# A change to a kernel

A Trainium2 kernel in Tile. Each change is traced through the code before it is run; then its result is given, and at the end why.

## The inputs

From the reference program:

~~~python
D_MODEL = 2048
BATCH = 1
SEQ = 256
DEPTH = 1
N_META = 16
D_MIX = 2 * D_MODEL
D_CONV = D_MIX // 2
CONV_GROUPS = 16
SHORT_CONV_W = 3
D_SSM = D_MIX - D_CONV
SSM_HEAD_DIM = 64
SSM_HEADS = D_SSM // SSM_HEAD_DIM
SSM_GROUPS = 8
SSM_HEADS_PER_GROUP = SSM_HEADS // SSM_GROUPS
SSM_STATE = 128
SSM_CONV_W = 4
CHUNK = 128
SSD_FRONT_PAD = CHUNK - N_META
D_XBC = D_SSM + 2 * SSM_GROUPS * SSM_STATE
D_IN_PROJ = 3 * D_CONV + D_SSM + D_XBC + SSM_HEADS
D_FF = 4 * D_MODEL
EPS = 1e-6
DT_MIN = 1e-3
DT_MAX = 1e-1
kernel_name = "hymba_shortconv_ssd_hybrid_layer"
_first_inputs = setup_inputs
_narrow_inputs = setup_inputs
~~~

The reference program's inputs, by name, type and shape:

~~~text
x: float32 [1, 256, 2048]
meta_tokens: float32 [16, 2048]
w_in: float32 [1, 2048, 12320]
short_conv_w: float32 [1, 3, 2048]
conv_norm_g: float32 [1, 2048]
ssm_conv_w: float32 [1, 4, 4096]
ssm_conv_b: float32 [1, 4096]
dt_bias: float32 [1, 32]
a_log: float32 [1, 32]
d_skip: float32 [1, 32]
ssm_norm_g: float32 [1, 2048]
w_out: float32 [1, 4096, 2048]
pre_mix_g: float32 [1, 2048]
post_mix_g: float32 [1, 2048]
pre_mlp_g: float32 [1, 2048]
post_mlp_g: float32 [1, 2048]
w_ff1: float32 [1, 2048, 8192]
w_ff2: float32 [1, 8192, 2048]
~~~

## The kernel

This version passes the check below. Parts that the changes do not touch are left out, as marked.

~~~python
from contextlib import ExitStack
import numpy as np
import concourse.bass as bass
import concourse.tile as tile
from concourse import mybir
from concourse._compat import with_exitstack
F32 = mybir.dt.float32
F32R = mybir.dt.float32r
AF = mybir.ActivationFunctionType
ALU = mybir.AluOpType
AX = mybir.AxisListType
P = 128
D = 2048
SEQ = 256
META = 16
T = SEQ + META
KD = D // P
DFF = 4 * D
NFF = DFF // P
NCONV = 16
TCARGS = dict(schedule_with_timeline_sim=True)
NGRP = 8
EPS = 1e-6
O_B, O_C, O_V, O_Z, O_X = 0, 2048, 4096, 6144, 8192
O_SB, O_SC, O_DT = 10240, 11264, 12288
V_G0, V_GCN, V_GSN, V_SCW, V_CW, V_CB, V_DSK, V_DTB, V_AL = (
    0, 16, 32, 48, 96, 224, 256, 272, 273)
NV = 274
C_ID, C_MASK, C_REP, C_SEL, C_M4, C_HOT, C_NS = (
    0, 128, 256, 384, 392, 396, 402)
NCST = 786
def bc(ap, axis, shape):
    return ap.unsqueeze(axis).broadcast_to(shape)
@with_exitstack
def hymba_layer(ctx: ExitStack, tc: tile.TileContext, ht, x, meta, vec, cst, g1, g2, g3,
                w_in, w_out, w_ff1, w_ff2, out):
    nc = tc.nc
    PSUM = bass.MemoryType.PSUM
    mm = nc.tensor.matmul
    tr = nc.tensor.transpose
    stt = nc.vector.scalar_tensor_tensor
    ts = nc.vector.tensor_scalar
    mul = nc.vector.tensor_mul
    act = nc.scalar.activation
    const = ctx.enter_context(tc.tile_pool(name="const", bufs=1))
    ring = ctx.enter_context(tc.tile_pool(name="ring", bufs=3))
    yctx = ctx.enter_context(ExitStack())
    nrm = yctx.enter_context(tc.tile_pool(name="nrm", bufs=1, side="right"))
    pm = ctx.enter_context(tc.tile_pool(name="pm", bufs=4, space=PSUM))
    pa = ctx.enter_context(tc.tile_pool(name="pa", bufs=3, space=PSUM))
    pn = ctx.enter_context(tc.tile_pool(name="pn", bufs=1, space=PSUM))
    def banks(i):
        if i % 2 == 0:
            return [pm.tile([P, 512], F32, tag="mm", name="mm") for _ in range(4)]
        return ([pa.tile([P, 512], F32, tag="aux", name="mm") for _ in range(3)]
                + [pn.tile([P, 512], F32, tag="n", name="mm")])
    def auxbank():
        return pa.tile([P, 512], F32, tag="aux", name="aux")
    def rsqrt(r, v, t):
        act(t, v, AF.Sqrt)
        nc.vector.reciprocal(r, t)
        stt(t, r, -0.5, v, op0=ALU.mult, op1=ALU.mult)
        mul(t, t, r)
        stt(r, t, 1.5, r, op0=ALU.add, op1=ALU.mult)
    aux, clock = [], [0]
    def later(delay, fn):
        aux.append((clock[0] + delay, fn))
    def chain(steps):
        if steps:
            (delay, fn), rest = steps[0], steps[1:]
            def run():
                fn()
                chain(rest)
            later(delay, run)
    def pump():
        clock[0] += 1
        due = [a for a in aux if a[0] <= clock[0]]
        if due:
            first = min(due, key=lambda a: a[0])
            aux.remove(first)
            first[1]()
    def drain():
        while aux:
            pump()
    def kp(w, k0, nk, c0, n):
        return w[k0 * P:(k0 + nk) * P, c0:c0 + n].rearrange("(k p) n -> p k n", p=P)
    groups = []
# ... lines 88 to 90 left out
    pieces = []
# ... lines 92 to 99 left out
    k_out = [2 * (8 * half + 2 * q + i) for q in range(4) for half in range(2) for i in range(2)]
    k_ff = list(range(0, NFF, 2))
    base_out = len(pieces)
    pieces += [(2, [(0, 1024, kp(w_out, k, 2, 1024 * h, 1024))]) for h in range(2) for k in k_out]
    base_ff1 = len(pieces)
    pieces += [(4, [(0, 512, kp(w_ff1, 4 * j, 4, 512 * n, 512))]) for n in range(16) for j in range(4)]
    base_ff2 = len(pieces)
    pieces += [(2, [(0, 1024, kp(w_ff2, k, 2, 1024 * h, 1024))]) for h in range(2) for k in k_ff]
    parts = {}
    def fetch(i):
        nk = pieces[i][0]
        got = []
        for t, d, n in (("raw", F32, 3), ("wh", F32R, 3), ("wl", F32R, 2)):
            if i == base_ff1 - 1 and t != "raw":
                pool, n = last, 1
            elif t == "wl" and i >= base_out + 2 and i % 3 == (1 if i < base_ff1 else 2):
                pool, n = wl3, 1
            else:
                pool = ring
            tile_ = pool.tile([P, 2048], d, tag=t, name=t, bufs=n)
            got.append(tile_.rearrange("p (k n) -> p k n", k=nk))
        return got
    def rows_in(i, raw, ks):
        for lo, hi, src in pieces[i][1]:
            nc.sync.dma_start(raw[:, ks, lo:hi], src[:, ks])
    def halve(raw, wh, wl, ks):
        nc.scalar.copy(wh[:, ks], raw[:, ks])
        nc.vector.tensor_sub(wl[:, ks], raw[:, ks], wh[:, ks])
    def load(i):
        if i >= len(pieces) or i in parts:
            return
        nk = pieces[i][0]
        raw, wh, wl = fetch(i)
        rows_in(i, raw, slice(0, nk))
        step = 1 if base_ff1 < i < base_ff1 + 3 else nk // 2
        for k in range(0, nk, step):
            halve(raw, wh, wl, slice(k, k + step))
        parts[i] = (wh, wl)
    def piece(i):
        for d in range(3):
            load(i + d)
        return parts[i]
    vec_sb = const.tile([P, NV], F32, name="vec_sb")
    cst_sb = const.tile([P, NCST], F32, name="cst_sb")
    ident = cst_sb[:, C_ID:C_ID + P]
    ones = const.tile([P, P], F32, name="ones")
    nc.vector.memset(ones, 1.0)
    nsel = nrm.tile([P, 6, 64], F32R, name="nsel")
    hot = nrm.tile([P, 6, P], F32R, name="hot")
    rhl = nrm.tile([P, SEQ], F32R, name="rhl")
    def vcol(i):
        return vec_sb[:, i:i + 1]
    ybuf = yctx.enter_context(tc.tile_pool(name="ybuf", bufs=1, side="right"))
    yt = [ybuf.tile([P, 2, SEQ], F32, tag=f"y{i}", name=f"y{i}") for i in range(16)]
    def scratch(tag, dtype=F32):
        t = nrm.tile([P, 2, SEQ], dtype, tag=tag, name=tag)
        return t.rearrange("p a b -> p (a b)")
    quarters = {}
    def sumsq(q, y2, rows):
# ... lines 159 to 165 left out
        def products():
            if q not in quarters:
                quarters[q] = [pn.tile([P, 512], F32, tag="n", name="nps"), 0]
            ps, n = quarters[q]
            for t, row in enumerate(rows):
                for s_ in (sqh, sql):
                    mm(ps[:64, :SEQ], lhsT=nsel[:, row], rhs=s_[:, t * SEQ:(t + 1) * SEQ],
                       start=(n == 0), stop=(n == 11))
                    n += 1
            quarters[q][1] = n
            if n == 12:
                norm_rows(q)
                chain([(8 if i == 0 else 1, lambda i=i: norm_apply(q, i)) for i in range(4)])
        later(5, products)
    def norm_rows(q):
        ps = quarters[q][0]
        v = scratch("nv")[:64, :SEQ]
        rt = scratch("nr")[:64]
        r, t = rt[:, :SEQ], rt[:, SEQ:]
        ts(v, ps[:64, :SEQ], EPS, None, op0=ALU.add)
        rsqrt(r, v, t)
        nc.vector.tensor_copy(rhl[:64], r)
        nc.vector.tensor_sub(rhl[32:64], r[32:64], rhl[32:64])
    def norm_apply(q, i):
        rb = auxbank()
        if i < 2:
            y2, gcol, slots = yt[2 * q + i], V_GCN + 4 * q + 2 * i, (2 * i, 2 * i + 1)
        else:
            y2, gcol, slots = yt[8 + 2 * q + i - 2], V_GSN + 4 * q + 2 * (i - 2), (2 + i,)
        for n, slot in enumerate(slots):
            mm(rb[:, n * SEQ:(n + 1) * SEQ], lhsT=hot[:, slot], rhs=rhl, start=True, stop=True)
        for t in range(2):
            n = t if i < 2 else 0
            stt(y2[:, t], y2[:, t], vcol(gcol + t), rb[:, n * SEQ:(n + 1) * SEQ],
                op0=ALU.mult, op1=ALU.mult)
    with ExitStack() as p1:
        xp = p1.enter_context(tc.tile_pool(name="xp", bufs=1, side="right"))
        sp = p1.enter_context(tc.tile_pool(name="sp", bufs=1))
        XH = [xp.tile([P, T], F32R, name=f"XH{k}") for k in range(KD)]
        XL = [xp.tile([P, T], F32R, name=f"XL{k}") for k in range(KD)]
        R0 = xp.tile([P, T], F32, name="R0")
        R0sq = xp.tile([P, T], F32, name="R0sq")
        dtt = xp.tile([P, 4, 32], F32, name="dtt")
        hlx = xp.tile([P, 2, P], F32, name="hlx")
        ah = xp.tile([P, 2, 4, P], F32R, name="ah")
        ecs = xp.tile([P, 2, 32], F32, name="ecs")
        carry = xp.tile([P, 32], F32, name="carry")
        xs0 = sp.tile([P, 2, T], F32, tag="xs", name="hs0", bufs=2)
        hs = [xs0[:, 0], xs0[:, 1]] + [yt[k].rearrange("p a b -> p (a b)")[:, :T] for k in range(2, KD)]
        wdt = sp.tile([P, 2, 256], F32, tag="xd", name="wdt").rearrange("p a b -> p (a b)")
        warm = xp.tile([P, 1], F32, name="warm")
        act(warm, ones[:, 0:1], AF.Square)
        nc.sync.dma_start(vec_sb, vec)
        nc.gpsimd.dma_start(cst_sb, cst)
        nc.gpsimd.dma_start(wdt.rearrange("p (k n) -> p k n", k=KD), kp(w_in, 0, KD, O_DT, 32))
        rq = xp.tile([P, 3, 3], F32, name="rq")
        def split_input(k):
            if k % 4 == 0:
                first.append(fetch(k // 4))
                parts[k // 4] = first[-1][1:]
            one = slice(k % 4, k % 4 + 1)
            nc.sync.dma_start(hs[k], ht[k * P:(k + 1) * P, :])
            rows_in(k // 4, first[-1][0], one)
            halve(*first[-1], one)
            act(XH[k], hs[k], AF.Copy, scale=vcol(V_G0 + k))
            stt(XL[k], hs[k], vcol(V_G0 + k), XH[k].bitcast(F32), op0=ALU.mult, op1=ALU.subtract)
        first = []
        def norm_input(k):
            xg = sp.tile([P, T], F32, tag="acc", name="xg", bufs=3)
            stt(xg, hs[k], vcol(V_G0 + k), R0, op0=ALU.mult, op1=ALU.mult)
            nc.scalar.copy(XH[k], xg)
            nc.vector.tensor_sub(XL[k], xg, XH[k])
        def input_norms():
            v, r, t = rq[:, 0], rq[:, 1], rq[:, 2]
            nc.vector.memset(v, 0.0)
            for i, (src, n) in enumerate(((meta, META), (x[:P], P), (x[P:], P))):
                xn = ring.tile([P, 2048], F32, tag="raw", name="xn")[:n]
                nc.sync.dma_start(xn, src)
                act(xn, xn, AF.Square, accum_out=v[:n, i:i + 1])
            ts(v, v, 1.0 / D, EPS, op0=ALU.mult, op1=ALU.add)
            rsqrt(r, v, t)
            dg = sp.tile([P, T], F32, tag="th", name="dg", bufs=2)
            ps = auxbank()
            for i, (lo, n) in enumerate(((0, META), (META, P), (META + P, P))):
                ts(dg[:n, lo:lo + n], ident[:n, :n], r[:n, i:i + 1], None, op0=ALU.mult)
                mm(ps[:, lo:lo + n], lhsT=ones[:n], rhs=dg[:n, lo:lo + n], start=True, stop=True)
            nc.scalar.copy(R0, ps[:, :T])
            act(R0sq, R0, AF.Square)
        def small(tag, dtype=F32):
            if tag not in ("e", "d", "sts"):
                return scratch(tag, dtype)
            shape = [P, 2, 256] if tag == "sts" else [P, 4, P]
            t = sp.tile(shape, dtype, tag=tag, name="dt_" + tag, bufs=2 if tag == "d" else 1)
            return t.rearrange("p a b -> p (a b)")
        dts = {}
        def dt_proj():
# ... lines 262 to 276 left out
            dts["dv"] = dv
        def dt_softplus(step):
            if step == 0:
                dts.update(zip(("e", "s", "q", "p", "dt"),
                               (small(n)[:32, :T] for n in ("sq", "nv", "nr", "e", "d"))))
            v, e, s_, q_, p_, dt_ = (dts[n] for n in ("dv", "e", "s", "q", "p", "dt"))
            if step == 0:
                stt(e, v, -1.0, v, op0=ALU.mult, op1=ALU.max)
                act(e, e, AF.Exp, scale=-1.0)
                ts(q_, e, 2.0, None, op0=ALU.add)
                nc.vector.reciprocal(q_, q_)
            elif step == 1:
                mul(s_, e, q_)
                mul(q_, s_, s_)
                ts(p_, q_, 1.0 / 15.0, None, op0=ALU.mult)
            elif step < 5:
                for n in ((13, 11), (9, 7), (5, 3))[step - 2]:
                    stt(p_, p_, 1.0 / n, q_, op0=ALU.add, op1=ALU.mult)
            else:
                stt(p_, p_, 1.0, s_, op0=ALU.add, op1=ALU.mult)
                ts(v, v, 0.0, None, op0=ALU.max)
                stt(dt_, p_, 2.0, v, op0=ALU.mult, op1=ALU.add)
        def dt_decay():
# ... lines 300 to 304 left out
            an = sp.tile([32, 1], F32, tag="an", name="an")
# ... lines 306 to 314 left out
            dl = sp.tile([32, 32], F32, tag="dl", name="dl")
            act(an, acs[:32, META + P - 1:META + P], AF.Exp)
            ts(dl, ident[:32, :32], an, None, op0=ALU.mult)
            dts.update(acs=acs, dd=dd, dl=dl)
        def dt_flip():
            dt_, dd = dts["dt"], dts["dd"]
            tq = auxbank()
# ... lines 322 to 333 left out
            nc.scalar.copy(carry, tq[:, 192:224])
        def dt_stack():
            acs = dts["acs"]
            rep = auxbank()
# ... lines 338 to 344 left out
            for c in range(2):
# ... lines 346 to 351 left out
                for lo, hi in ((64, 96), (96, 128)):
                    nc.vector.tensor_copy(ah[lo:hi, c], bc(m4[lo:hi], 2, [32, 4, P]))
        def dt_consts():
            ts(vec_sb[:, V_CW:V_DSK], vec_sb[:, V_CW:V_DSK], 0.5, None, op0=ALU.mult)
            nc.vector.tensor_copy(nsel.rearrange("p i m -> p (i m)"), cst_sb[:, C_NS:C_NS + 384])
            for i in range(6):
                nc.vector.tensor_copy(hot[:, i], cst_sb[:, C_HOT + i:C_HOT + i + 1].broadcast_to([P, P]))
            nc.vector.memset(rhl.bitcast(F32), 0.0)
        pers = p1.enter_context(tc.tile_pool(name="pers", bufs=1))
        xem, bmt = [], []
        for i in range(2):
            a = pers.tile([P, 256], F32, name=f"xem{i}")
            b = pers.tile([P, P], F32, name=f"bmt{i}")
# ... lines 365 to 368 left out
        def conv4(ps, ft, width, off, dst):
            n = off + width
            raw = sp.tile([P, T], F32, tag="ev", name="ev", bufs=2)
            nc.scalar.copy(raw[:, :n], ps)
            acc = sp.tile([P, T], F32, tag="acc", name="acc", bufs=3)[:, :width]
            th = sp.tile([P, T], F32, tag="th", name="th", bufs=2)[:, :width]
# ... lines 375 to 383 left out
        def silu2(dst, z):
            th = sp.tile([P, T], F32, tag="th", name="th", bufs=2)
            act(th[:, :SEQ], z, AF.Tanh, scale=0.5)
            stt(dst, th[:, :SEQ], 1.0, z, op0=ALU.add, op1=ALU.mult)
        def first_gate(g, t):
            mul(sz[g][:, t], sz[g][:, t], R0[:, META:])
            silu2(sz[g][:, t], sz[g][:, t])
        def heads(ap):
            return ap.rearrange("p (h d) -> p h d", h=4)
        def ssd(g, xs, bf, cf):
            xe, bm = xem[g % 2], bmt[g % 2]
            sel = cst_sb[:, C_SEL + g:C_SEL + g + 1]
            xd = sp.tile([P, 2, 256], F32, tag="xd", name="xd")
            xe1 = sp.tile([P, 256], F32, tag="xe1", name="xe1")
            b1 = sp.tile([P, P], F32, tag="b1", name="b1")
            cb = sp.tile([P, 2, P], F32, tag="cb", name="cb")
            sts = sp.tile([P, 2, 256], F32, tag="sts", name="sts")
            yk = sp.tile([P, 2, 256], F32, tag="e", name="yk")
            ds = []
            got = {}
            def dts_of(i, n):
                return bc(dtt[:n, i, 4 * g:4 * g + 4], 2, [n, 4, 64])
            def flip_x():
                t1 = auxbank()
                for c in range(2):
                    for t in range(2):
                        tr(t1[:, (2 * c + t) * P:(2 * c + t + 1) * P],
                           xs[:, t, META + P * c:META + P * (c + 1)], ident)
                for c in range(2):
                    mul(heads(xd[:, c]), heads(t1[:, c * 256:(c + 1) * 256]), dts_of(c, P))
                mul(heads(xe1), heads(t1[:, 0:256]), dts_of(2, P))
            def flip_b():
                t2 = auxbank()
                for t in range(2):
                    tr(t2[:META, t * P:(t + 1) * P], xs[:, t, :META], ident)
                tr(t2[:META, 256:384], bf[:, :META], ident)
                tr(t2[:, 384:512], bf[:, META:META + P], ident)
                mul(heads(xe[:META]), heads(t2[:META, 0:256]), dts_of(3, META))
                nc.scalar.copy(bm[:META], t2[:META, 256:384])
                nc.scalar.copy(b1, t2[:, 384:512])
            def c_times_b():
                cbp = auxbank()
                for c in range(2):
                    mm(cbp[:, c * P:(c + 1) * P], lhsT=bf[:, META + P * c:META + P * (c + 1)],
                       rhs=cf[:, P * c:P * (c + 1)], start=True, stop=True)
                mul(cb, cbp[:, :256].rearrange("p (a b) -> p a b", a=2),
                    bc(cst_sb[:, C_MASK:C_MASK + P], 1, [P, 2, P]))
            def states():
                s_ = auxbank()
                mm(s_[:, 0:256], lhsT=bm, rhs=xe, start=True, stop=True)
                mm(s_[:, 256:512], lhsT=b1, rhs=xe1, start=True, stop=True)
                nc.scalar.copy(sts[:, 0], s_[:, 0:256])
                mul(heads(sts[:, 1]), heads(sts[:, 0]), bc(carry[:, 4 * g:4 * g + 4], 2, [P, 4, 64]))
                nc.vector.tensor_add(sts[:, 1], sts[:, 1], s_[:, 256:512])
            def within(c):
                def run():
                    lg = sp.tile([P, P], F32R, tag="lg", name="lg", bufs=2)
                    ts(lg, hlx[:, c], sel, None, op0=ALU.mult)
                    def products():
                        pd = auxbank()
                        mm(pd, lhsT=lg, rhs=ah[:, c].rearrange("p r l -> p (r l)"), start=True, stop=True)
                        d_ = sp.tile([P, 4, P], F32, tag="d", name="d_", bufs=2)
                        df = d_.rearrange("p r l -> p (r l)")
                        ts(df, pd, 0.0, None, op0=ALU.min)
                        act(df, df, AF.Exp)
                        ds.append(d_)
                        mul(d_, d_, bc(cb[:, c], 1, [P, 4, P]))
                    later(1, products)
                return run
            def from_start():
                po = auxbank()
                for c in range(2):
                    mm(po[:, 256 * c:256 * (c + 1)], lhsT=cf[:, P * c:P * (c + 1)], rhs=sts[:, c],
                       start=True, stop=True)
                for c in range(2):
                    mul(heads(yk[:, c]), heads(po[:, 256 * c:256 * (c + 1)]),
                        bc(ecs[:, c, 4 * g:4 * g + 4], 2, [P, 4, 64]))
            def outputs(c):
                if c == 0:
                    got["y"] = auxbank()
                for t in range(2):
                    for j in range(2):
                        r = 2 * t + j
                        mm(got["y"][64 * j:64 * (j + 1), t * 256 + c * P:t * 256 + (c + 1) * P],
                           lhsT=xd[:, c, r * 64:(r + 1) * 64], rhs=ds[c][:, r], start=True, stop=True)
            def flip_y():
                yo = auxbank()
                for c in range(2):
                    for t in range(2):
                        tr(yo[:, t * 256 + c * P:t * 256 + (c + 1) * P], yk[:, c, t * P:(t + 1) * P], ident)
                y2 = yt[8 + g]
                nc.vector.tensor_add(y2, y2, yo.rearrange("p (t l) -> p t l", t=2))
                stt(y2, sz.pop(g), 0.5, y2, op0=ALU.mult, op1=ALU.mult)
            def gate():
                y2 = yt[8 + g]
                for t in range(2):
                    stt(y2[:, t], xs[:, t, META:], vcol(V_DSK + 2 * g + t),
                        got["y"][:, t * SEQ:(t + 1) * SEQ], op0=ALU.mult, op1=ALU.add)
            def norm():
                sumsq(g // 2, yt[8 + g], (4 + g % 2,))
            chain([(5, flip_x), (1, flip_b), (1, c_times_b), (1, within(0)),
                   (1, states), (1, within(1)), (1, from_start), (1, lambda: outputs(0)), (1, lambda: outputs(1)),
                   (0, gate), (1, flip_y), (1, norm)])
        def product(o, wh, wl, k, f, kk, lo):
            fs = slice(f * P, (f + 1) * P)
            mm(o, lhsT=wh[:, k, fs], rhs=XH[kk][:, lo:], start=(kk == 0), stop=False)
            mm(o, lhsT=wh[:, k, fs], rhs=XL[kk][:, lo:], start=False, stop=False)
            mm(o, lhsT=wl[:, k, fs], rhs=XH[kk][:, lo:], start=False, stop=(kk == KD - 1))
        t_lo = {"z": META, "b": META, "c": META - 2, "v": META - 2}
        for gi, (kind, idx) in enumerate(groups):
            raw_x = gi < 4
            ps = banks(0)
            if kind == "s":
                xs = sp.tile([P, 2, T], F32, tag="xs", name="xs", bufs=2)
                bf = sp.tile([P, T], F32, tag="bf", name="bf", bufs=2)
                cf = sp.tile([P, SEQ], F32, tag="cf", name="cf", bufs=2)
            elif kind == "z":
                for g in (2 * idx, 2 * idx + 1):
                    sz[g] = sp.tile([P, 2, SEQ], F32, tag="sz", name="sz", bufs=2)
            elif kind == "c":
                cs_t = sp.tile([P, 4, SEQ + 2], F32, tag="cs", name="cs_t")
            for j in range(4):
                if gi == 0:
                    for k in range(4 * (j + (j > 0)), min(4 * j + 8, KD)):
                        split_input(k)
                if gi > 0 or j == 3:
                    for d in range(3):
                        load(4 * gi + j + d)
                if gi == 1 and j == 1:
                    input_norms()
                wh, wl = parts[4 * gi + j]
                if gi == 4:
                    for k in range(4 * j, 4 * j + 4):
                        norm_input(k)
                if gi == 0:
                    for k in range(4):
                        for f in range(4):
                            product(ps[f][:, :SEQ], wh, wl, k, f, 4 * j + k, META)
                for f in range(4):
                    if kind == "s":
                        lo = 0 if f < 3 else META - 4
                    else:
                        lo = t_lo[kind]
                    o = ps[f][:, :T - lo]
                    for k in range(4 if gi else 0):
                        product(o, wh, wl, k, f, 4 * j + k, lo)
                    if j < 3:
                        pump()
                        continue
                    if kind == "s":
                        if f < 2:
                            conv4(o, 2 * idx + f, T, 0, xs[:, f])
                        elif f == 2:
                            conv4(o, 16 + idx, T, 0, bf)
                        else:
                            conv4(o, 24 + idx, SEQ, 4, cf)
                    elif kind == "z":
# ... lines 541 to 549 left out
                    elif kind == "v":
                        ft = 4 * idx + f
                        q = sp.tile([P, T], F32, tag="ev", name="q", bufs=2)[:, :SEQ + 2]
# ... lines 553 to 557 left out
                    else:
                        yy = yt[2 * idx + f // 2][:, f % 2]
                        mul(yy, yy, o)
                        if raw_x:
                            mul(yy, yy, R0[:, META:])
                        if f % 2:
                            later(1, lambda q=idx, i=f // 2: sumsq(q, yt[2 * q + i], (2 * i, 2 * i + 1)))
                    pump()
            if gi == 1:
                steps = [(1, lambda g=g, t=t: first_gate(g, t)) for g in range(2) for t in range(2)]
                steps += [(1, dt_proj)] + [(2 if i < 2 else 1, lambda i=i: dt_softplus(i)) for i in range(6)]
                chain(steps + [(1, dt_decay), (6, dt_stack), (1, dt_flip), (1, dt_consts)])
            if kind == "s":
                ssd(idx, xs, bf, cf)
    jit = ctx.enter_context(tc.tile_pool(name="jit", bufs=3))
    wl3 = ctx.enter_context(tc.tile_pool(name="wl3", bufs=1))
    left = ctx.enter_context(tc.tile_pool(name="left", bufs=1))
    def tok_stationary(base, korder, src, parity, dst, gain, ssq, tail, done, between):
        npc = len(korder)
        split = {}
        def prep(i):
            if i <= 2 * npc:
                load(base + i)
            if i >= 2 * npc or i in split:
                return
            yh = jit.tile([P, 2, SEQ], F32R, tag="jh", name="jh")
            yl = jit.tile([P, 2, SEQ], F32R, tag="jl", name="jl")
            s = src[korder[i % npc] // 2]
            nc.scalar.copy(yh, s)
            nc.vector.tensor_sub(yl, s, yh)
            split[i] = (yh, yl)
        def products(o, h, i, blk, nb):
            ns, bs = slice(512 * nb, 512 * (nb + 1)), slice(blk * P, (blk + 1) * P)
            wh, wl = parts[base + npc * h + i]
            yh, yl = split[npc * h + i]
            for k in range(2):
                first, last = i == 0 and k == 0, i == npc - 1 and k == 1
                mm(o, lhsT=yh[:, k, bs], rhs=wh[:, k, ns], start=first, stop=False)
                mm(o, lhsT=yh[:, k, bs], rhs=wl[:, k, ns], start=False, stop=False)
                mm(o, lhsT=yl[:, k, bs], rhs=wh[:, k, ns], start=False, stop=last)
        def leave(o, h, blk, nb):
            ns = slice(1024 * h + 512 * nb, 1024 * h + 512 * (nb + 1))
            square_sum(o, ssq[:, blk, 2 * h + nb:2 * h + nb + 1])
            if h == 1 and nb == 1:
                mean_square(ssq[:, blk])
            mul(dst[:, blk, ns], o, gain[:, ns])
        for h in range(2):
            four = banks(parity + h)
            ps = [four[:2], four[2:]]
            n = npc - tail if h == 1 else npc - 1
            for i in range(n):
                for d in range(3):
                    prep(npc * h + i + d)
                for blk in range(2):
                    for nb in range(2):
                        products(ps[blk][nb], h, i, blk, nb)
                        pump()
            for i in range(n, npc + (h == 0)):
                prep(npc * h + i)
            prep(npc * (h + 1))
            for blk in range(2):
                for nb in range(2):
                    for i in range(n, npc):
                        products(ps[blk][nb], h, i, blk, nb)
                        pump()
                        if h == 1:
                            between(blk, nb, i - n)
                    leave(ps[blk][nb], h, blk, nb)
                if h == 1:
                    done(blk)
    def square_sum(ap, total):
        junk = left.tile([P, 512], F32, tag="junk", name="junk")
        act(junk, ap, AF.Square, accum_out=total)
    def mean_square(sums):
        nc.vector.reduce_sum(rv[:, 0:1], sums, axis=AX.X)
        ts(rv[:, 0:1], rv[:, 0:1], 1.0 / D, EPS, op0=ALU.mult, op1=ALU.add)
    def rstd(dst):
        rsqrt(dst, rv[:, 0:1], rv[:, 1:2])
    hres = left.tile([P, 2, D], F32, name="hres")
    ssq = left.tile([P, 3, 2, 4], F32, name="ssq")
    rr = left.tile([P, 3, 2], F32, name="rr")
    rv = left.tile([P, 2], F32, name="rv")
    R2 = left.tile([P, SEQ], F32, name="R2")
    dg2 = left.tile([P, 2, P], F32, name="dg2")
    xpool = ExitStack()
    xr = xpool.enter_context(tc.tile_pool(name="xr", bufs=1))
    xt = [xr.tile([P, D], F32, name=f"xt{blk}") for blk in range(2)]
    last = xpool.enter_context(tc.tile_pool(name="last", bufs=1))
    gains = xpool.enter_context(tc.tile_pool(name="gains", bufs=1))
    g1t = gains.tile([P, D], F32, name="g1t")
    g2t = gains.tile([P, D], F32, name="g2t")
    for t, src in ((g1t, g1), (g2t, g2)):
        nc.scalar.dma_start(t, src.partition_broadcast(P).rearrange("p a b -> p (a b)"))
    for blk in range(2):
        nc.scalar.dma_start(xt[blk], x[blk * P:(blk + 1) * P, :])
    flips = {}
    def residual(blk):
        r = rr[:, 0, blk:blk + 1]
        rstd(r)
        for c in range(4):
            ns = slice(512 * c, 512 * (c + 1))
            stt(hres[:, blk, ns], hres[:, blk, ns], r, xt[blk][:, ns], op0=ALU.mult, op1=ALU.add)
            mul(xt[blk][:, ns], hres[:, blk, ns], g2t[:, ns])
    def flip(blk, c):
        tp = flips[blk][c]
        for k in range(4):
            tr(tp[:, k * P:(k + 1) * P], xt[blk][:, (4 * c + k) * P:(4 * c + k + 1) * P], ident)
    def between(blk, nb, i):
        if blk == 1 and nb == 1 and i < 2:
            if not flips:
                flips[0] = banks(0)
            flip(0, i)
    tok_stationary(base_out, k_out, yt, 0, hres, g1t, ssq[:, 0], 3, residual, between)
    drain()
    flip(0, 2)
    flip(0, 3)
    flips[1] = banks(1)
    xpool.close()
    yctx.close()
    h2pool = ExitStack()
    h2p = h2pool.enter_context(tc.tile_pool(name="h2p", bufs=1, reuse_waits="tile"))
    hbp = ctx.enter_context(tc.tile_pool(name="hbp", bufs=1, side="right"))
    hb = [hbp.tile([P, 2, SEQ], F32, tag=f"h{i}", name=f"h{i}") for i in range(NFF // 2)]
    H2 = {c: [h2p.tile([P, 4, SEQ], F32R, tag=f"h2{a}{c}", name=f"h2{a}{c}") for a in "hl"]
          for c in (2, 3, 0, 1)}
    for c in range(4):
        with tc.high_priority(offset=400 if c == 0 else 0):
            flip(1, c)
            for blk in range(2):
                bs = slice(blk * P, (blk + 1) * P)
                tp = flips[blk][c].rearrange("p (k t) -> p k t", k=4)
                hi, lo = H2[c]
                end_act = nc.scalar.copy(hi[:, :, bs], tp)
                end_dve = nc.vector.tensor_sub(lo[:, :, bs], tp, hi[:, :, bs])
        if c == 0:
            first_dve, first_act = end_dve, end_act
    def second_norm():
        for blk in range(2):
            for nb in range(4):
                square_sum(hres[:, blk, 512 * nb:512 * (nb + 1)], ssq[:, 1, blk, nb:nb + 1])
            mean_square(ssq[:, 1, blk])
            rstd(rr[:, 1, blk:blk + 1])
            ts(dg2[:, blk], ident, rr[:, 1, blk:blk + 1], None, op0=ALU.mult)
        def spread():
            r2p = auxbank()
            for blk in range(2):
                mm(r2p[:, blk * P:(blk + 1) * P], lhsT=ones, rhs=dg2[:, blk], start=True, stop=True)
            nc.scalar.copy(R2, r2p[:, :SEQ])
        later(3, spread)
    tpool = h2pool.enter_context(tc.tile_pool(name="tpool", bufs=2))
    for n in range(16):
        ps = banks(n)
        for j in range(4):
            if n == 0 and j == 0:
                with tc.issue_after(first_dve.ins), tc.issue_after(first_act.ins):
                    piece(base_ff1)
            wh, wl = piece(base_ff1 + 4 * n + j)
            for f in range(4):
                fs = slice(f * P, (f + 1) * P)
                o = ps[f][:, :SEQ]
                for k in range(4):
                    kk = 4 * j + k
                    hh, hl = (t[:, k] for t in H2[j])
                    mm(o, lhsT=wh[:, k, fs], rhs=hh, start=(kk == 0), stop=False)
                    mm(o, lhsT=wh[:, k, fs], rhs=hl, start=False, stop=False)
                    mm(o, lhsT=wl[:, k, fs], rhs=hh, start=False, stop=(kk == KD - 1))
                pump()
                if j == 3:
                    ft = 4 * n + f
                    t_ = tpool.tile([P, SEQ], F32, tag="t", name="t_")
                    stt(t_, o, 0.0, R2, op0=ALU.max, op1=ALU.mult)
                    act(hb[ft // 2][:, ft % 2], t_, AF.Square)
            if n == 0 and j == 1:
                with tc.issue_after(end_act.ins):
                    second_norm()
    h2pool.close()
    fr = ctx.enter_context(tc.tile_pool(name="fr", bufs=1))
    fg = fr.tile([P, 2, D], F32, name="fg")
    g3t = fr.tile([P, D], F32, name="g3t")
    nc.scalar.dma_start(g3t, g3.partition_broadcast(P).rearrange("p a b -> p (a b)"))
    def result(blk):
        r = rr[:, 2, blk:blk + 1]
        rstd(r)
        for nb in range(4):
            ns = slice(512 * nb, 512 * (nb + 1))
            stt(fg[:, blk, ns], fg[:, blk, ns], r, hres[:, blk, ns], op0=ALU.mult, op1=ALU.add)
            nc.sync.dma_start(out[blk * P:(blk + 1) * P, ns], fg[:, blk, ns])
    tok_stationary(base_ff2, k_ff, hb, 0, fg, g3t, ssq[:, 2], 2, result, lambda *a: None)
def _constants():
    c = np.zeros((P, NCST), np.float32)
    p = np.arange(P)
    c[p, C_ID + p] = 1.0
    c[:, C_MASK:C_MASK + P] = np.where(p[None, :] >= p[:, None], 1.0, 0.0)
    c[p % 32, C_REP + p] = 1.0
    for g in range(NGRP):
        c[:, C_SEL + g] = (p % 32) // 4 == g
    for r in range(4):
        c[:, C_M4 + r] = (p % 32) % 4 == r
    for i in range(6):
        c[:, C_HOT + i] = (p % 32 == i) & (p < 64)
        for m in (i, 32 + i):
            c[:, C_NS + 64 * i + m] = 1.0 / 128 if i < 4 else 1.0 / 256
    return c
def kernel(**inputs):
    import concourse.bacc as bacc
    from concourse.bass_utils import run_bass_kernel_spmd
    a = {k: np.asarray(v) for k, v in inputs.items()}
    def cols(v):
        return np.asarray(v).reshape(-1, P).T
    vec = np.concatenate([
        cols(a["pre_mix_g"][0]), cols(a["conv_norm_g"][0]),
        cols(a["ssm_norm_g"][0]),
        *[cols(a["short_conv_w"][0, k]) for k in range(3)],
        *[cols(a["ssm_conv_w"][0, k]) for k in range(4)],
        cols(a["ssm_conv_b"][0]),
        cols(np.repeat(a["d_skip"][0], 64)),
        np.tile(a["dt_bias"][0], 4)[:, None], np.tile(a["a_log"][0], 4)[:, None],
    ], axis=1)
    arrays = {
        "ht": np.ascontiguousarray(np.concatenate([a["meta_tokens"], a["x"][0]], axis=0).T),
        "x": np.ascontiguousarray(a["x"][0]),
        "meta": np.ascontiguousarray(a["meta_tokens"]),
        "vec": np.ascontiguousarray(vec),
        "cst": _constants(),
        "g1": np.ascontiguousarray(a["post_mix_g"]),
        "g2": np.ascontiguousarray(a["pre_mlp_g"]),
        "g3": np.ascontiguousarray(a["post_mlp_g"]),
        "w_in": np.ascontiguousarray(a["w_in"][0]),
        "w_out": np.ascontiguousarray(a["w_out"][0]),
        "w_ff1": np.ascontiguousarray(a["w_ff1"][0]),
        "w_ff2": np.ascontiguousarray(a["w_ff2"][0]),
    }
    nc = bacc.Bacc("TRN2", target_bir_lowering=False, num_devices=1)
    args = [nc.dram_tensor(n, v.shape, F32, kind="ExternalInput").ap() for n, v in arrays.items()]
    args.append(nc.dram_tensor("out", (SEQ, D), F32, kind="ExternalOutput").ap())
    with tile.TileContext(nc, **TCARGS) as tc:
        hymba_layer(tc, *args)
    r = run_bass_kernel_spmd(nc, [arrays], core_ids=[0])
    return r.results[0]["out"].reshape(1, SEQ, D)
~~~

## The check

Each version is built for the chip and then run in the instruction-level simulator with its race detector on. The run must end, and the outputs must be finite and agree with the reference within bounds. A version can fail by a data race, a semaphore race, a deadlock, NaN or inf, wrong values, a read of memory that it has not written, or a refusal by the build. The simulator fills memory that was never written with NaN and refuses most reads of bytes that still belong to an earlier tile. Tile gives a tile its slot at its first write; tiles of one tag take their slots in the order in which the code first writes them, while other ready work may be reordered; a deadlock over slots is found when the kernel is built. The race detector takes semaphore waits and drains, with what follows from them, as order. Queue order serves between TensorE's matmuls and transposes, except in the row-tile case below; on another engine it does not order a compute instruction's write after an earlier compute instruction's read, whatever the distance. It also counts as data races, when nothing orders them, two engines on one PSUM bank and 32-partition quadrant, reads included; two matmuls from different row tiles of one tiling mode into one bank and quadrant; and two Pool instructions in which different Q7 cores both read or both write the same 16 partitions, the cores being counted from each operand's start partition. A wait on an engine's compute instruction covers its earlier compute instructions. Most reads of SBUF or PSUM bytes last written under another tensor's name are refused, padding included.

## Change 1, to the kernel above

~~~diff
--- before.py
+++ after.py
@@ -1,4 +1,4 @@
-from contextlib import ExitStack
+from contextlib import ExitStack, nullcontext
 import numpy as np
 import concourse.bass as bass
 import concourse.tile as tile
@@ -18,21 +18,23 @@
 DFF = 4 * D
 NFF = DFF // P
 NCONV = 16
+TAIL = 3
+FL = {(1,0,2):(0,),(1,1,0):(1,),(1,1,2):(2,3)}
 TCARGS = dict(schedule_with_timeline_sim=True)
 NGRP = 8
 EPS = 1e-6
 O_B, O_C, O_V, O_Z, O_X = 0, 2048, 4096, 6144, 8192
 O_SB, O_SC, O_DT = 10240, 11264, 12288
-V_G0, V_GCN, V_GSN, V_SCW, V_CW, V_CB, V_DSK, V_DTB, V_AL = (
-    0, 16, 32, 48, 96, 224, 256, 272, 273)
-NV = 274
+V_G0, V_GCN, V_GSN, V_SCW, V_CW, V_CB, V_DSK, V_DTB, V_AL, V_G2 = (
+    0, 16, 32, 48, 96, 224, 256, 272, 273, 274)
+NV = 290
 C_ID, C_MASK, C_REP, C_SEL, C_M4, C_HOT, C_NS = (
     0, 128, 256, 384, 392, 396, 402)
 NCST = 786
 def bc(ap, axis, shape):
     return ap.unsqueeze(axis).broadcast_to(shape)
 @with_exitstack
-def hymba_layer(ctx: ExitStack, tc: tile.TileContext, ht, x, meta, vec, cst, g1, g2, g3,
+def hymba_layer(ctx: ExitStack, tc: tile.TileContext, ht, x, meta, vec, cst, g1, g3,
                 w_in, w_out, w_ff1, w_ff2, out):
     nc = tc.nc
     PSUM = bass.MemoryType.PSUM
@@ -56,11 +58,15 @@
                 + [pn.tile([P, 512], F32, tag="n", name="mm")])
     def auxbank():
         return pa.tile([P, 512], F32, tag="aux", name="aux")
-    def rsqrt(r, v, t):
+    def rsqrt(r, v, t, u, meanwhile=None):
         act(t, v, AF.Sqrt)
+        if meanwhile:
+            meanwhile()
+        else:
+            ts(u, v, -0.5, None, op0=ALU.mult)
         nc.vector.reciprocal(r, t)
-        stt(t, r, -0.5, v, op0=ALU.mult, op1=ALU.mult)
-        mul(t, t, r)
+        mul(t, r, r)
+        mul(t, t, u)
         stt(r, t, 1.5, r, op0=ALU.add, op1=ALU.mult)
     aux, clock = [], [0]
     def later(delay, fn):
@@ -128,12 +134,16 @@
     def load(i):
         if i >= len(pieces) or i in parts:
             return
-        nk = pieces[i][0]
+        nk, ff1 = pieces[i][0], base_ff1 <= i < base_ff2
         raw, wh, wl = fetch(i)
         rows_in(i, raw, slice(0, nk))
-        step = 1 if base_ff1 < i < base_ff1 + 3 else nk // 2
-        for k in range(0, nk, step):
-            halve(raw, wh, wl, slice(k, k + step))
+        for k in range(0, nk, 1 if ff1 else nk // 2):
+            if ff1:
+                g = vcol(V_G2 + (i - base_ff1) % 4 * 4 + k)
+                act(wh[:, k], raw[:, k], AF.Copy, scale=g)
+                stt(wl[:, k], raw[:, k], g, wh[:, k].bitcast(F32), op0=ALU.mult, op1=ALU.subtract)
+            else:
+                halve(raw, wh, wl, slice(k, k + nk // 2))
         parts[i] = (wh, wl)
     def piece(i):
         for d in range(3):
@@ -183,7 +193,7 @@
         rt = scratch("nr")[:64]
         r, t = rt[:, :SEQ], rt[:, SEQ:]
         ts(v, ps[:64, :SEQ], EPS, None, op0=ALU.add)
-        rsqrt(r, v, t)
+        rsqrt(r, v, t, v)
         nc.vector.tensor_copy(rhl[:64], r)
         nc.vector.tensor_sub(rhl[32:64], r[32:64], rhl[32:64])
     def norm_apply(q, i):
@@ -215,9 +225,7 @@
         wdt = sp.tile([P, 2, 256], F32, tag="xd", name="wdt").rearrange("p a b -> p (a b)")
         warm = xp.tile([P, 1], F32, name="warm")
         act(warm, ones[:, 0:1], AF.Square)
-        nc.sync.dma_start(vec_sb, vec)
-        nc.gpsimd.dma_start(cst_sb, cst)
-        nc.gpsimd.dma_start(wdt.rearrange("p (k n) -> p k n", k=KD), kp(w_in, 0, KD, O_DT, 32))
+        nc.sync.dma_start(vec_sb[:, :V_GCN], vec[:, :V_GCN])
         rq = xp.tile([P, 3, 3], F32, name="rq")
         def split_input(k):
             if k % 4 == 0:
@@ -229,6 +237,9 @@
             halve(*first[-1], one)
             act(XH[k], hs[k], AF.Copy, scale=vcol(V_G0 + k))
             stt(XL[k], hs[k], vcol(V_G0 + k), XH[k].bitcast(F32), op0=ALU.mult, op1=ALU.subtract)
+            if k == 8:
+                nc.sync.dma_start(vec_sb[:, V_GCN:], vec[:, V_GCN:])
+                nc.sync.dma_start(cst_sb, cst)
         first = []
         def norm_input(k):
             xg = sp.tile([P, T], F32, tag="acc", name="xg", bufs=3)
@@ -243,7 +254,7 @@
                 nc.sync.dma_start(xn, src)
                 act(xn, xn, AF.Square, accum_out=v[:n, i:i + 1])
             ts(v, v, 1.0 / D, EPS, op0=ALU.mult, op1=ALU.add)
-            rsqrt(r, v, t)
+            rsqrt(r, v, t, v)
             dg = sp.tile([P, T], F32, tag="th", name="dg", bufs=2)
             ps = auxbank()
             for i, (lo, n) in enumerate(((0, META), (META, P), (META + P, P))):
@@ -511,11 +522,13 @@
                         load(4 * gi + j + d)
                 if gi == 1 and j == 1:
                     input_norms()
+                    nc.sync.dma_start(wdt.rearrange("p (k n) -> p k n", k=KD), kp(w_in, 0, KD, O_DT, 32))
                 wh, wl = parts[4 * gi + j]
                 if gi == 4:
                     for k in range(4 * j, 4 * j + 4):
                         norm_input(k)
-                if gi == 0:
+                fmajor = gi > 0 or j == 3
+                if not fmajor:
                     for k in range(4):
                         for f in range(4):
                             product(ps[f][:, :SEQ], wh, wl, k, f, 4 * j + k, META)
@@ -525,7 +538,7 @@
                     else:
                         lo = t_lo[kind]
                     o = ps[f][:, :T - lo]
-                    for k in range(4 if gi else 0):
+                    for k in range(4 if fmajor else 0):
                         product(o, wh, wl, k, f, 4 * j + k, lo)
                     if j < 3:
                         pump()
@@ -566,13 +579,13 @@
             if gi == 1:
                 steps = [(1, lambda g=g, t=t: first_gate(g, t)) for g in range(2) for t in range(2)]
                 steps += [(1, dt_proj)] + [(2 if i < 2 else 1, lambda i=i: dt_softplus(i)) for i in range(6)]
-                chain(steps + [(1, dt_decay), (6, dt_stack), (1, dt_flip), (1, dt_consts)])
+                chain(steps + [(1, dt_decay), (20, dt_stack), (1, dt_flip), (1, dt_consts)])
             if kind == "s":
                 ssd(idx, xs, bf, cf)
     jit = ctx.enter_context(tc.tile_pool(name="jit", bufs=3))
     wl3 = ctx.enter_context(tc.tile_pool(name="wl3", bufs=1))
     left = ctx.enter_context(tc.tile_pool(name="left", bufs=1))
-    def tok_stationary(base, korder, src, parity, dst, gain, ssq, tail, done, between):
+    def tok_stationary(base, korder, src, parity, dst, gain, ssq, r, tail, done, between, late=None):
         npc = len(korder)
         split = {}
         def prep(i):
@@ -596,11 +609,21 @@
                 mm(o, lhsT=yh[:, k, bs], rhs=wl[:, k, ns], start=False, stop=False)
                 mm(o, lhsT=yl[:, k, bs], rhs=wh[:, k, ns], start=False, stop=last)
         def leave(o, h, blk, nb):
-            ns = slice(1024 * h + 512 * nb, 1024 * h + 512 * (nb + 1))
-            square_sum(o, ssq[:, blk, 2 * h + nb:2 * h + nb + 1])
-            if h == 1 and nb == 1:
-                mean_square(ssq[:, blk])
-            mul(dst[:, blk, ns], o, gain[:, ns])
+            i = 2 * h + nb
+            ns = slice(512 * i, 512 * (i + 1))
+            square_sum(o, ssq[:, blk, i:i + 1])
+            v, u = rv[:, blk, 0:1], rv[:, blk, 2:3]
+            if i < 3:
+                mul(dst[:, blk, ns], o, gain[:, ns])
+            if i == 2:
+                mean_square(v, ssq[:, blk, :3])
+                ts(u, v, -0.5, None, op0=ALU.mult)
+            if i == 3:
+                stt(v, ssq[:, blk, 3:], 1.0 / D, v, op0=ALU.mult, op1=ALU.add)
+                stt(u, ssq[:, blk, 3:], -0.5 / D, u, op0=ALU.mult, op1=ALU.add)
+                def last_gain():
+                    mul(dst[:, blk, ns], o, gain[:, ns])
+                rstd(r[:, blk:blk + 1], blk, (lambda: late.append(last_gain)) if late == [blk] else last_gain)
         for h in range(2):
             four = banks(parity + h)
             ps = [four[:2], four[2:]]
@@ -615,28 +638,29 @@
             for i in range(n, npc + (h == 0)):
                 prep(npc * h + i)
             prep(npc * (h + 1))
+            behind = None
             for blk in range(2):
                 for nb in range(2):
                     for i in range(n, npc):
-                        products(ps[blk][nb], h, i, blk, nb)
+                        with tc.issue_after(behind.ins) if behind else nullcontext():
+                            products(ps[blk][nb], h, i, blk, nb)
                         pump()
-                        if h == 1:
-                            between(blk, nb, i - n)
+                        behind = between(blk, nb, i - n) if h == 1 else None
                     leave(ps[blk][nb], h, blk, nb)
                 if h == 1:
                     done(blk)
     def square_sum(ap, total):
         junk = left.tile([P, 512], F32, tag="junk", name="junk")
         act(junk, ap, AF.Square, accum_out=total)
-    def mean_square(sums):
-        nc.vector.reduce_sum(rv[:, 0:1], sums, axis=AX.X)
-        ts(rv[:, 0:1], rv[:, 0:1], 1.0 / D, EPS, op0=ALU.mult, op1=ALU.add)
-    def rstd(dst):
-        rsqrt(dst, rv[:, 0:1], rv[:, 1:2])
+    def mean_square(v, sums):
+        nc.vector.reduce_sum(v, sums, axis=AX.X)
+        ts(v, v, 1.0 / D, EPS, op0=ALU.mult, op1=ALU.add)
+    def rstd(dst, blk, meanwhile=None):
+        rsqrt(dst, *(rv[:, blk, i:i + 1] for i in range(3)), meanwhile)
     hres = left.tile([P, 2, D], F32, name="hres")
     ssq = left.tile([P, 3, 2, 4], F32, name="ssq")
     rr = left.tile([P, 3, 2], F32, name="rr")
-    rv = left.tile([P, 2], F32, name="rv")
+    rv = left.tile([P, 2, 3], F32, name="rv")
     R2 = left.tile([P, SEQ], F32, name="R2")
     dg2 = left.tile([P, 2, P], F32, name="dg2")
     xpool = ExitStack()
@@ -645,58 +669,65 @@
     last = xpool.enter_context(tc.tile_pool(name="last", bufs=1))
     gains = xpool.enter_context(tc.tile_pool(name="gains", bufs=1))
     g1t = gains.tile([P, D], F32, name="g1t")
-    g2t = gains.tile([P, D], F32, name="g2t")
-    for t, src in ((g1t, g1), (g2t, g2)):
-        nc.scalar.dma_start(t, src.partition_broadcast(P).rearrange("p a b -> p (a b)"))
+    nc.scalar.dma_start(g1t, g1.partition_broadcast(P).rearrange("p a b -> p (a b)"))
     for blk in range(2):
         nc.scalar.dma_start(xt[blk], x[blk * P:(blk + 1) * P, :])
-    flips = {}
-    def residual(blk):
+    flips, H2 = {}, {}
+    h2pool = ExitStack()
+    def residual(blk, cs=range(4)):
         r = rr[:, 0, blk:blk + 1]
-        rstd(r)
+        for c in cs:
+            step = P if (blk, c) == (1, 0) else 512
+            for lo in range(512 * c, 512 * (c + 1), step):
+                ns = slice(lo, lo + step)
+                end = stt(hres[:, blk, ns], hres[:, blk, ns], r, xt[blk][:, ns], op0=ALU.mult, op1=ALU.add)
+        return end
+    def flip(blk, c):
+        tp = flips[blk][c].rearrange("p (k t) -> p k t", k=4)
+        bs = slice(blk * P, (blk + 1) * P)
+        hi, lo = (t[:, :, bs] for t in H2[c])
+        for k in range(4):
+            flips["last"] = tr(tp[:, k], hres[:, blk, (4 * c + k) * P:(4 * c + k + 1) * P], ident)
+        step = 1 if (blk, c) == (1, 0) else 4
+        for k in range(0, 4, step):
+            ks = slice(k, k + step)
+            end_act = nc.scalar.copy(hi[:, ks], tp[:, ks])
+            end_dve = nc.vector.tensor_sub(lo[:, ks], tp[:, ks], hi[:, ks])
+        return end_act, end_dve
+    def open_h2():
+        yctx.close()
+        h2p = h2pool.enter_context(tc.tile_pool(name="h2p", bufs=1, side="right", reuse_waits="tile"))
         for c in range(4):
-            ns = slice(512 * c, 512 * (c + 1))
-            stt(hres[:, blk, ns], hres[:, blk, ns], r, xt[blk][:, ns], op0=ALU.mult, op1=ALU.add)
-            mul(xt[blk][:, ns], hres[:, blk, ns], g2t[:, ns])
-    def flip(blk, c):
-        tp = flips[blk][c]
-        for k in range(4):
-            tr(tp[:, k * P:(k + 1) * P], xt[blk][:, (4 * c + k) * P:(4 * c + k + 1) * P], ident)
+            H2[c] = [h2p.tile([P, 4, SEQ], F32R, tag=f"h2{a}{c}", name=f"h2{a}{c}") for a in "hl"]
+        flips[0] = banks(0)
     def between(blk, nb, i):
-        if blk == 1 and nb == 1 and i < 2:
+        for c in FL.get((blk, nb, i), ()):
             if not flips:
-                flips[0] = banks(0)
-            flip(0, i)
-    tok_stationary(base_out, k_out, yt, 0, hres, g1t, ssq[:, 0], 3, residual, between)
+                open_h2()
+            flip(0, c)
+        return flips.pop("last", None)
+    late = [1]
+    tok_stationary(base_out, k_out, yt, 0, hres, g1t, ssq[:, 0], rr[:, 0], TAIL,
+                   lambda blk: blk or residual(blk), between, late)
     drain()
-    flip(0, 2)
-    flip(0, 3)
     flips[1] = banks(1)
-    xpool.close()
-    yctx.close()
-    h2pool = ExitStack()
-    h2p = h2pool.enter_context(tc.tile_pool(name="h2p", bufs=1, reuse_waits="tile"))
-    hbp = ctx.enter_context(tc.tile_pool(name="hbp", bufs=1, side="right"))
-    hb = [hbp.tile([P, 2, SEQ], F32, tag=f"h{i}", name=f"h{i}") for i in range(NFF // 2)]
-    H2 = {c: [h2p.tile([P, 4, SEQ], F32R, tag=f"h2{a}{c}", name=f"h2{a}{c}") for a in "hl"]
-          for c in (2, 3, 0, 1)}
     for c in range(4):
-        with tc.high_priority(offset=400 if c == 0 else 0):
-            flip(1, c)
-            for blk in range(2):
-                bs = slice(blk * P, (blk + 1) * P)
-                tp = flips[blk][c].rearrange("p (k t) -> p k t", k=4)
-                hi, lo = H2[c]
-                end_act = nc.scalar.copy(hi[:, :, bs], tp)
-                end_dve = nc.vector.tensor_sub(lo[:, :, bs], tp, hi[:, :, bs])
+        if c == 3:
+            with tc.issue_after(first_dve.ins):
+                late[1]()
+        end = residual(1, (c,))
+        end_act, end_dve = flip(1, c)
         if c == 0:
             first_dve, first_act = end_dve, end_act
+    xpool.close()
+    hbp = ctx.enter_context(tc.tile_pool(name="hbp", bufs=1, reuse_waits="tile"))
+    hb = [hbp.tile([P, 2, SEQ], F32, tag=f"h{i}", name=f"h{i}") for i in range(NFF // 2)]
     def second_norm():
         for blk in range(2):
             for nb in range(4):
                 square_sum(hres[:, blk, 512 * nb:512 * (nb + 1)], ssq[:, 1, blk, nb:nb + 1])
-            mean_square(ssq[:, 1, blk])
-            rstd(rr[:, 1, blk:blk + 1])
+            mean_square(rv[:, blk, 0:1], ssq[:, 1, blk])
+            rstd(rr[:, 1, blk:blk + 1], blk)
             ts(dg2[:, blk], ident, rr[:, 1, blk:blk + 1], None, op0=ALU.mult)
         def spread():
             r2p = auxbank()
@@ -704,7 +735,7 @@
                 mm(r2p[:, blk * P:(blk + 1) * P], lhsT=ones, rhs=dg2[:, blk], start=True, stop=True)
             nc.scalar.copy(R2, r2p[:, :SEQ])
         later(3, spread)
-    tpool = h2pool.enter_context(tc.tile_pool(name="tpool", bufs=2))
+    tpool = ctx.enter_context(tc.tile_pool(name="tpool", bufs=2))
     for n in range(16):
         ps = banks(n)
         for j in range(4):
@@ -731,18 +762,17 @@
                 with tc.issue_after(end_act.ins):
                     second_norm()
     h2pool.close()
-    fr = ctx.enter_context(tc.tile_pool(name="fr", bufs=1))
+    fr = ctx.enter_context(tc.tile_pool(name="fr", bufs=1, side="right"))
     fg = fr.tile([P, 2, D], F32, name="fg")
     g3t = fr.tile([P, D], F32, name="g3t")
     nc.scalar.dma_start(g3t, g3.partition_broadcast(P).rearrange("p a b -> p (a b)"))
     def result(blk):
         r = rr[:, 2, blk:blk + 1]
-        rstd(r)
         for nb in range(4):
             ns = slice(512 * nb, 512 * (nb + 1))
             stt(fg[:, blk, ns], fg[:, blk, ns], r, hres[:, blk, ns], op0=ALU.mult, op1=ALU.add)
             nc.sync.dma_start(out[blk * P:(blk + 1) * P, ns], fg[:, blk, ns])
-    tok_stationary(base_ff2, k_ff, hb, 0, fg, g3t, ssq[:, 2], 2, result, lambda *a: None)
+    tok_stationary(base_ff2, k_ff, hb, 0, fg, g3t, ssq[:, 2], rr[:, 2], 2, result, lambda *a: None)
 def _constants():
     c = np.zeros((P, NCST), np.float32)
     p = np.arange(P)
@@ -772,6 +802,7 @@
         cols(a["ssm_conv_b"][0]),
         cols(np.repeat(a["d_skip"][0], 64)),
         np.tile(a["dt_bias"][0], 4)[:, None], np.tile(a["a_log"][0], 4)[:, None],
+        cols(a["pre_mlp_g"][0]),
     ], axis=1)
     arrays = {
         "ht": np.ascontiguousarray(np.concatenate([a["meta_tokens"], a["x"][0]], axis=0).T),
@@ -780,7 +811,6 @@
         "vec": np.ascontiguousarray(vec),
         "cst": _constants(),
         "g1": np.ascontiguousarray(a["post_mix_g"]),
-        "g2": np.ascontiguousarray(a["pre_mlp_g"]),
         "g3": np.ascontiguousarray(a["post_mlp_g"]),
         "w_in": np.ascontiguousarray(a["w_in"][0]),
         "w_out": np.ascontiguousarray(a["w_out"][0]),
~~~

### Trace

1. The diff, hunk by hunk.
 - Imports and constants: `TAIL`, `FL`, `V_G2` = 274, `NV` = 290; the `g2` argument goes.
 - `rsqrt` takes `u` and an optional `meanwhile`; its callers change.
 - `load` scales the ff1 pieces by `vcol(V_G2 + ...)`.
 - `vec_sb` is loaded in two DMAs. `cst_sb` moves into `split_input` at `k == 8`, and `wdt` (tag "xd") moves to gi 1, j 1.
 - `fmajor`: gi 0, j 3 takes the f-outer order.
 - `chain`: the delay before `dt_stack` goes from 6 to 20.
 - `tok_stationary`: `r`, `late`, `behind`; `rv` becomes [P, 2, 3].
 - `residual`, `flip`, `open_h2`, `between`: H2 is opened on the right during the out product, and `flip` reads `hres`.
 - `hbp` goes to the left, `fr` to the right, `tpool` to ctx; `vec` gets 16 more columns.

2. `rsqrt`. Does `u = v` spoil the input of the root? `act(t, v, AF.Sqrt)` is traced first, then `ts(u, v, -0.5, ...)` in place, then `mul(t, r, r)`, `mul(t, t, u)` and `stt(r, t, 1.5, r, ...)`. This gives r(1.5 - 0.5 v r²), as before. The in-place write against the ScalarE read is a dependence that Tile tracks. With `meanwhile`, `u` must exist already: `leave` writes `rv[:, blk, 2:3]` at i == 2 and completes it at i == 3. The sums agree: (s0+s1+s2)/D + EPS, plus s3/D. This closes.

3. ff1 scale. For piece n, j the index is `(i - base_ff1) % 4 * 4 + k` = 4j + k, at most 15, so the column is at most 289. `cols(a["pre_mlp_g"][0])` is appended last, at column 274, after `a_log` at 273. Row block kk of `w_ff1` is multiplied by gain kk, which replaces the gain on the activations. The values agree.

4. Split loads. `split_input` runs k 0..7 at j 0, 8..11 at j 1 and 12..15 at j 2. It reads only `vcol(V_G0 + k)`, below V_GCN = 16, so the first DMA covers it. The rest and `cst_sb` are issued at k = 8. The first printed reader of `ident` is `input_norms`, at gi 1. `wdt` is written at gi 1, j 1, and `dt_proj` runs from the chain set up after gi 1. These close.

5. `fmajor`. Group 0 must be 256 columns wide, because the unchanged branch writes `ps[f][:, :SEQ]` from META. In the new branch `o = ps[f][:, :T - lo]`, and lo = META gives the same 256 columns. Start is at kk 0 and stop at kk 15, with a bank per f. This closes.

6. The chain delay. What must come after `dt_consts`? It is printed in full and is the writer of `nsel`, of `hot`, and of the zeros in `rhl`. The reader of `nsel` is `products` inside `sumsq`: `lhsT=nsel[:, row]`. No data dependence in the trace creates the missing order; only the pump count does. So pumps are counted, with 0 at the end of gi 1.
 Each group pumps 16 times: four f for each of four j. `chain` reschedules from inside `run`, so delays add up. The gates run at 1, 2, 3, 4; `dt_proj` at 5; softplus at 7, 9, 10, 11, 12, 13; `dt_decay` at 14. Then `dt_stack` is due at 34 (20 before the change), `dt_flip` at 35 (was 21) and `dt_consts` at 36 (was 22).

7. When does the first `sumsq` run? The list of `groups` is left out, so the printed lines have to bound it. The `else` branch does `mul(yy, yy, o)` and then `if raw_x: mul(yy, yy, R0[:, META:])`, and `raw_x = gi < 4`; so the "b" kind is written to occur within the first four groups. `hs[0]` and `hs[1]` sit in `xs0` while `hs[2..15]` occupy `yt[2..15]` until `norm_input` at gi 4. This leaves `yt[0]` and `yt[1]` for quarter 0, which "b" of idx 0 uses. `first_gate` for g 0 and 1 needs "z" 0 before, and "b" multiplies a `yy` that must exist already. The order z, c, v, b puts "b" at gi 3; an earlier place would only make its `sumsq` earlier.
 gi 3 takes pumps 17 to 32, with j 3 at 29 to 32. At f 1 the clock is 29, and `later(1, ... sumsq ...)` is due at 30 and runs in that pump. There `later(5, products)` is due at 35. At f 3 the clock is 31: `sumsq` runs at 32 and its products are due at 37.

8. The tie at 35. At pump 34 `dt_stack` runs and appends `dt_flip`, due at 35. `products` was appended at 30, so it stands earlier in `aux`. `min(due, key=lambda a: a[0])` returns the first of equal keys, which is `products`. At pump 35, then, the matmul with `nsel[:, 0]` is issued. `dt_flip` runs at 36 and makes `dt_consts` due at 37. At 37 the second `products` (appended at 32) wins the tie again, and `dt_consts` runs at 38.
 Might another aux entry shift this in favour? In this kernel no entry besides those counted here is due at these pumps, and `dt_consts` cannot be due before 36. Even with the tie won by `dt_flip`, `products`, with key 35, would go before `dt_consts`, with key 36. Both orders put `products` first.
 With the old delay, `dt_consts` ran at 22, well before 35. That is why the earlier text wrote `nsel` in time.

9. Consequence. Twelve matmuls make up quarter 0 (`stop=(n == 11)`). The eight from rows 0..3 are traced before `nc.vector.tensor_copy(nsel.rearrange(...), ...)`. Tile derives RAW edges from the tile's access history; with no earlier write of `nsel` there is no RAW edge, and the later copy becomes a write after these reads. `nsel` is a tile of the `nrm` pool with its own tag, and no printed line writes it earlier. The matmul reads memory never written, which is NaN in the simulator. `hot` and `rhl` are used in `norm_apply`, only after n reaches 12, so they come later and are safe.

10. Remaining places: `late`. It starts as [1]; for blk 1 `late == [blk]` holds, so `last_gain` is appended, and `late[1]()` runs at c 3 before `residual(1, (3,))` reads that quarter of `hres`. `flips[1][3]` is the `pn` tile behind the bank that `last_gain` reads, and its first write comes after. The second call has `late=None`, so `last_gain` runs at once. This closes.

11. `FL` with tail 3: (1,0,2) opens H2 and flips chunk 0, (1,1,0) chunk 1, (1,1,2) chunks 2 and 3. `done(0)` has traced `residual(0)` before blk 1 starts. All `yt` reads in `prep` are traced before the tail, so `yctx.close()` leaves no later user in the printed code.

12. Space in the ff1 phase, in bytes per partition, small tiles rounded up to 32: const 4864, ring 65536, jit 12288, wl3 8192, left 20640, hb 65536, tpool 2048, h2p 32768. The total is 211872, against about 208 KiB = 212992 usable, as the Trainium skill's SBUF page gives it. It fits by about 1,000. `fr` needs 24576 in place of h2p's 32768.

13. Weighing. The late phase, the sums and the space close. The longer delay puts the first read of `nsel` (pump 35) ahead of its only printed write (pump 36 at the earliest, 38 by the tie rule). This is fixed when the kernel is traced and does not depend on the schedule. The group list is left out, but the printed `raw_x` line and the buffer sharing bound it. The forecast is a read of memory never written; the build might meet the same fault as a tile without a slot.

Verdict before the run: it reads memory that it has not written, or goes out of bounds (chance of passing: 8 in 100).

### Result

The version read memory that it had not written, or went out of bounds.

~~~text
RuntimeError: Attempt to read data for sbuf tensor nsel_77 (id: 9) accessed memory that's uninitialized
~~~

## Trying a fix

Steps 6 to 9 found this fault. The message's `nsel` is the tile read by the first `products` at pump 35, before `dt_consts` writes it at pump 38. In `nsel_77 (id: 9)`, the suffix and id are only labels. The chain must finish before pump 35.

~~~diff
--- before.py
+++ after.py
@@ -580,5 +580,5 @@
                 steps = [(1, lambda g=g, t=t: first_gate(g, t)) for g in range(2) for t in range(2)]
                 steps += [(1, dt_proj)] + [(2 if i < 2 else 1, lambda i=i: dt_softplus(i)) for i in range(6)]
-                chain(steps + [(1, dt_decay), (20, dt_stack), (1, dt_flip), (1, dt_consts)])
+                chain(steps + [(1, dt_decay), (12, dt_stack), (1, dt_flip), (1, dt_consts)])
             if kind == "s":
                 ssd(idx, xs, bf, cf)
~~~

With `dt_decay` at 14, a delay of 12 puts `dt_stack` at 26, `dt_flip` at 27 and `dt_consts` at 28. All precede the first `sumsq` at 30 and its products at 35, if the group order is as likely. The delay stays double the old 6, and no buffer grows. Work left out of the print keeps its old order against `sumsq`. The remaining risk is a later fault in the output or ff1 phase that the first one hid. Chance of passing: 87 in 100.

The patched version passed the check.

The run confirms that an earlier `dt_consts` suffices, and shows no second fault; the patched version was not run on a chip. The patch cures the fault and gives up 8 of the 14 pumps that the change added. "The chain must finish before pump 35" asks too much: `dt_consts` alone had to come before the read. By the printed lines it could stand before `dt_stack` with the 20 kept, but parts of `dt_stack` and `dt_flip` are left out. That left-out work keeps its old order is a guess.

## Why change 1 failed

The code decides the case: Tile orders a read only after writes already traced, so a copy traced later orders nothing before the reads. Before the change, only the short delay put the copy ahead of the reads in the trace, and from that order Tile drew the dependence.

A chip would be harmed too (not run): by the code, eight matmuls of quarter 0 would take whatever bytes lay in that tile, and the norm of that quarter would come from them.

The trace in hindsight. Steps 6 to 9 decided it, by the real cause: their pump counts and the tie recount. The byte total of 211872 in step 12 recounts too.

Step 7 rested on the left-out group list and bounded it from `raw_x` and the sharing of `yt`; the failed run and the pass of the patched version agree with it. The first result settles the doubt of step 13: the build accepted the kernel, and the simulator met the read. The trace named no second fault, and the patched version showed none.

To carry over. When a delay in a pumped chain of deferred work is lengthened, recount the pump of every later link, and check that each link which writes a tile still runs before the first reader that needs its values, deferred or not, ties in the queue included.
